# A change to a kernel

A Trainium2 kernel in raw Bass. Each change is traced through the code before it is run; then its result is given, and at the end why.

## The inputs

From the reference program:

~~~python
D_MODEL = 1024
BATCH = 1
SEQ = 1024
DEPTH = 1
CHUNK = 64
HG_HEADS = 4
HG_DK = 128
HG_DV = 128
HG_QK_W = HG_HEADS * HG_DK
HG_V_W = HG_HEADS * HG_DV
ATT_HEADS = 8
ATT_KV_HEADS = 2
ATT_GROUP = ATT_HEADS // ATT_KV_HEADS
ATT_DH = 64
ATT_Q_W = ATT_HEADS * ATT_DH
ATT_KV_W = ATT_KV_HEADS * ATT_DH
WINDOW = 128
WINDOW_CHUNKS = WINDOW // CHUNK
MIX_W = HG_V_W + ATT_Q_W
IN_WIDTHS = (HG_QK_W, HG_QK_W, HG_V_W, HG_V_W, ATT_Q_W, ATT_KV_W, ATT_KV_W)
IN_DIM = sum(IN_WIDTHS)
IN_SPLITS = tuple(sum(IN_WIDTHS[:i + 1]) for i in range(len(IN_WIDTHS) - 1))
N_BUCKETS = 32
MAX_DISTANCE = 128
N_GROUPS = 4
EXPERTS_PER_GROUP = 8
N_EXPERTS = N_GROUPS * EXPERTS_PER_GROUP
TOP_K = 2
D_EXPERT = 512
EXPERT_BLOCK = 256
ALPHA = (2.0 * DEPTH) ** 0.25
BETA = (8.0 * DEPTH) ** -0.25
EPS = 1e-5
kernel_name = "hybrid_hgrn2_swa_sink_hmoe_block"
_drawn_inputs = setup_inputs
def setup_inputs(seed: int = 0) -> dict:
    key = jax.random.key(seed)
    ks = jax.random.split(key, 24)
    L, D = DEPTH, D_MODEL
    def nrm(k, shape, scale):
        return jax.random.normal(k, shape, jnp.float32) * scale
    col_scale = jnp.concatenate([
        jnp.ones((2 * HG_QK_W,), jnp.float32), jnp.full((HG_V_W,), BETA, jnp.float32),
        jnp.ones((HG_V_W + ATT_Q_W + ATT_KV_W,), jnp.float32), jnp.full((ATT_KV_W,), BETA, jnp.float32)])
    return {
        "x": nrm(ks[0], (BATCH, SEQ, D), 1.0),
        "c": nrm(ks[1], (BATCH, D), 1.0),
        "w_in": nrm(ks[2], (L, D, IN_DIM), D ** -0.5) * col_scale,
        "b_in": nrm(ks[3], (L, IN_DIM), 0.02),
        "w_out": nrm(ks[4], (L, MIX_W, D), MIX_W ** -0.5) * BETA,
        "hg_lower": nrm(ks[5], (L + 1, HG_QK_W), 1.0),
        "hg_norm": 1.0 + nrm(ks[6], (L, HG_DV), 0.02),
        "attn_sinks": nrm(ks[7], (L, ATT_HEADS), 0.5),
        "rel_bias": nrm(ks[8], (N_BUCKETS, ATT_HEADS), 0.5),
        "ada_w": nrm(ks[9], (L, D, 6 * D), 0.5 * D ** -0.5),
        "ada_b": nrm(ks[10], (L, 6 * D), 0.02),
        "ln1_g": 1.0 + nrm(ks[11], (L, D), 0.02),
        "ln1_b": nrm(ks[12], (L, D), 0.02),
        "ln2_g": 1.0 + nrm(ks[13], (L, D), 0.02),
        "ln2_b": nrm(ks[14], (L, D), 0.02),
        "w_group": nrm(ks[15], (L, D, N_GROUPS), D ** -0.5),
        "b_group": nrm(ks[16], (L, N_GROUPS), 0.01),
        "w_sub": nrm(ks[17], (L, D, N_EXPERTS), D ** -0.5),
        "b_sub": nrm(ks[18], (L, N_EXPERTS), 0.01),
        "w1": nrm(ks[19], (L, N_EXPERTS, D, D_EXPERT), D ** -0.5),
        "w3": nrm(ks[20], (L, N_EXPERTS, D, D_EXPERT), D ** -0.5) * BETA,
        "w2": nrm(ks[21], (L, N_EXPERTS, D_EXPERT, D), D_EXPERT ** -0.5) * BETA,
    }
def setup_inputs(seed=0):
    import zlib
    import numpy as np
    out = dict(_drawn_inputs(seed))
    spreads = {}
    factors = {'b_in': 8.0,
     'hg_lower': 8.0,
     'hg_norm': 38.069,
     'attn_sinks': 64.0,
     'rel_bias': 8.0,
     'ada_b': 7.154,
     'ln1_g': 7.925,
     'ln1_b': 8.016,
     'ln2_g': 7.618,
     'ln2_b': 7.876,
     'b_group': 64.0,
     'b_sub': 64.0,
     'w_group': 5.041,
     'w_sub': 5.306,
     'w1': 4.964,
     'w3': 4.593,
     'w2': 4.613}
    for name, (base, spread) in spreads.items():
        noise = np.random.default_rng([zlib.crc32(name.encode()), seed]).standard_normal(out[name].shape)
        drawn = base * np.exp(spread * noise) if base else spread * noise
        out[name] = __import__('jax').numpy.asarray(drawn.astype(out[name].dtype))
    for name, factor in factors.items():
        out[name] = (out[name] * factor).astype(out[name].dtype)
    return out
~~~

## The kernel

This version passes the check below. Parts that the changes do not touch are left out, as marked.

~~~python
from contextlib import ExitStack
import numpy as np
import concourse.bass as bass
from concourse import mybir
P = 128
D = 1024
T = 1024
KD = D // P
NT = T // P
CHUNK = 64
HEADS = 4
HALF = 512
UNITS = HEADS * 2
LEVELS = [32, 16, 8, 4, 2, 1]
AH = 8
KVH = 2
GRP = 4
DH = 64
BAND = 192
DIFFS = 320
NE = 32
NG = 4
EPG = 8
DE = 512
MAX_BLOCKS = 48
COLS = MAX_BLOCKS + 2
ALPHA = 2.0 ** 0.25
EPS = 1e-5
NEG = -1.0e30
SLOT = 4096
OUTS = [((1, 1024, 1024), "float32")]
def block_kernel(nc, x, c, w_in, b_in_row, b_in_cols, w_out, hg_lower_cols, hg_norm, attn_sinks, rel_bias,
# ... lines 33 to 35 left out
    ALU, ACT, AX = mybir.AluOpType, mybir.ActivationFunctionType, mybir.AxisListType
    ctx = ExitStack()
    with ctx:
        def sb(name, shape, dt=f32):
            return ctx.enter_context(nc.sbuf_tensor(name, shape, dt))
        def sem(name):
            return ctx.enter_context(nc.semaphore(name))
        ring = sb("ring", [P, 6 * SLOT])
# ... lines 44 to 55 left out
        def slot(s):
            return ring[:, s * SLOT:(s + 1) * SLOT]
# ... lines 58 to 62 left out
        cut = [0]
        def part(n):
            cut[0] += n
            assert cut[0] <= 17792, cut[0]
            return area[:, cut[0] - n:cut[0]]
# ... lines 68 to 80 left out
        cut[0] = hg0
# ... lines 82 to 91 left out
        cut[0] = 0
# ... lines 93 to 102 left out
        before = part(9 * NE).rearrange("p (t e) -> p t e", t=9)
# ... lines 104 to 107 left out
        cut[0] = 0
# ... lines 109 to 113 left out
        yo = [part(D) for _ in range(2)]
        gt2, g2, b2 = part(D), part(D), part(D)
        ya = [ring[:, i * D:(i + 1) * D] for i in range(2)]
        yb = [ring[:, (2 + i) * D:(3 + i) * D] for i in range(2)]
        fo = [ring[:, (4 + i) * D:(5 + i) * D] for i in range(2)]
        at = [0]
        def bit(*shape):
            n = int(np.prod(shape))
            at[0] += n
            assert at[0] <= 1024
            v = small[:, at[0] - n:at[0]]
            if len(shape) == 2:
                v = v.rearrange("p (a b) -> p a b", a=shape[0])
            return v
# ... lines 128 to 158 left out
        blki = sb("blki", [P, 2, NT], i32)
        rowi = sb("rowi", [P, 2, NT], i32)
        addri = sb("addri", [P, 2, NT], i32)
        ebi = sb("ebi", [P, 48], i32)
        npi = sb("npi", [P, 2], i32)
        slot_tok = sb("slot_tok", [P, COLS], i32)
        pick = [sb(f"pick{i}", [P, 1], i32) for i in range(2)]
        ps = ctx.enter_context(nc.psum_tensor("ps", [P, 8 * 512], f32))
        def bank(b, n=1):
            return ps[:, b * 512:(b + n) * 512]
        diffs_d = nc.dram_tensor("diffs_d", [P, AH, DIFFS], f32).ap()
        gates_d = nc.dram_tensor("gates_d", [2, D], f32).ap()
        n2_d = nc.dram_tensor("n2_d", [T, D], f32).ap()
        table_d = nc.dram_tensor("table_d", [P * COLS, 1], i32).ap()
        y_d = nc.dram_tensor("y_d", [(MAX_BLOCKS + 2) * P, D], f32).ap()
        piece_in = [sem(f"piece_in{s}") for s in range(4)]
        consts_in, cols_in, rows_in, x_in = sem("consts_in"), sem("cols_in"), sem("rows_in"), [sem("x_in0"), sem("x_in1")]
        set_up, filled = sem("set_up"), sem("filled")
        cond_e, cond_ready = sem("cond_e"), sem("cond_ready")
        xn_ready, xt_done, xt_evac = sem("xn_ready"), sem("xt_done"), sem("xt_evac")
        ada_summed, mod_done, mod_read, row_out = sem("ada_summed"), sem("mod_done"), sem("mod_read"), sem("row_out")
        lowexp = sem("lowexp")
        rel_rows, trep_done, trep_read, diffs_out, bias_in, bias_ready = (
            sem("rel_rows"), sem("trep_done"), sem("trep_read"), sem("diffs_out"), sem("bias_in"), sem("bias_ready"))
        v_done, v_evac = sem("v_done"), sem("v_evac")
        z_done, z_act, z_dve, z_sig, q_dec = (sem(n) for n in ("z_done", "z_act", "z_dve", "z_sig", "q_dec"))
        var_ready, rstd_ready, rms_ready = sem("var_ready"), sem("rstd_ready"), sem("rms_ready")
        blocks_out, spare_out = sem("blocks_out"), sem("spare_out")
        row_ready, sa_clear = sem("row_ready"), sem("sa_clear")
# ... lines 188 to 199 left out
        w1_in, w3_in, w2_in = ([sem(f"{n}_in{b}") for b in range(2)] for n in ("w1", "w3", "w2"))
        pick_ready = sem("pick_ready")
        xg_in = [sem(f"xg_in{b}") for b in range(2)]
        xg_t, xT_evac, g_done, u2_done, silu_out, hid_ready, ht_done, ht_evac, y_done, y_act, y_dve = (sem(n) for n in (
            "xg_t", "xT_evac", "g_done", "u2_done", "silu_out", "hid_ready", "ht_done", "ht_evac", "y_done",
            "y_act", "y_dve"))
        y_out = [sem(f"y_out{b}") for b in range(2)]
        ya_in, yb_in = [sem("ya_in0"), sem("ya_in1")], [sem("yb_in0"), sem("yb_in1")]
        ys_read, fin_ready, fin_out = sem("ys_read"), sem("fin_ready"), [sem("fin_out0"), sem("fin_out1")]
        fin_rows = sem("fin_rows")
        v_chain, a_chain, p_chain = sem("v_chain"), sem("a_chain"), sem("p_chain")
        held = {0: ["ada0", "hi", "hf", "wo1"], 1: ["ada1", "kv", "hq"],
# ... lines 212 to 214 left out
        W_COL = {"hq": 0, "hf": 512, "hi": 1024, "hg": 1536, "aq": 2048, "kv": 2560}
        Z0 = 10
        Z_ALL = Z0 + 3 * UNITS
        def arrived(eng, name):
            s, n = place[name]
            eng.wait_ge(piece_in[s], 16 * n)
        def view(name, n=512):
            return slot(place[name][0])[:, 0:KD * n].rearrange("p (k f) -> p k f", k=KD)
# ... lines 223 to 226 left out
        def _(sp):
            def load(name, src, dst):
                s, n = place[name]
                sp.dma_start(dst, src).then_inc(piece_in[s], 16)
            def load_ada(n):
                load(f"ada{n}", ada_v[:, :, n * 512:(n + 1) * 512], view(f"ada{n}"))
            def load_z(name, n=512):
                load(name, w_in_v[:, :, W_COL[name]:W_COL[name] + n], view(name, n))
            for n in range(4):
                load_ada(n)
            sp.wait_ge(ada_summed, 1)
            load_z("hi")
            sp.wait_ge(ada_summed, 2)
            load_z("kv", 256)
            for n in range(4, 12):
                sp.wait_ge(ada_summed, n - 1)
                load_ada(n)
            sp.wait_ge(v_done, NT)
            load_z("hf")
            sp.wait_ge(ada_summed, 11)
            load_z("aq")
            sp.wait_ge(z_done, 2)
            load_z("hq")
            sp.wait_ge(ada_summed, 12)
            load_z("hg")
            sp.wait_ge(z_done, Z0)
            load("wo0", w_out[0, 0:512, :].rearrange("(m p) n -> p m n", p=P), slot(2).rearrange("p (m n) -> p m n", m=4))
            sp.wait_ge(z_done, Z_ALL - 2)
            wo1 = slot(0).rearrange("p (m n) -> p m n", m=4)
            for g in range(KVH):
                rows = w_out[0, 512 + g * 256:768 + g * 256, :].rearrange("(j p) n -> p j n", p=DH)
                sp.dma_start(wo1[g * DH:(g + 1) * DH, :, :], rows).then_inc(piece_in[0], 16)
            sp.wait_ge(plan_ready, 1)
            pairs = sp.value_load(npi[0:1, 0:1], min_val=1, max_val=MAX_BLOCKS // 2)
            with sp.Fori(0, pairs) as i:
                for b in range(2):
                    j = i * 2 + b
                    e = sp.value_load(ebi[0:1, bass.ds(j, 1)], min_val=0, max_val=NE - 1)
                    sp.wait_ge(g_done, j + 1)
                    sp.dma_start(slot(3 * b), w1[0][bass.ds(e, 1)].rearrange("o (p k) f -> (o p) (k f)", p=P)).then_inc(w1_in[b], 16)
                    sp.wait_ge(u2_done, j + 1)
                    sp.dma_start(slot(3 * b + 1), w3[0][bass.ds(e, 1)].rearrange("o (p k) f -> (o p) (k f)", p=P)).then_inc(w3_in[b], 16)
                    sp.wait_ge(y_done, j * 2)
                    sp.dma_start(slot(3 * b + 2), w2[0][bass.ds(e, 1)].rearrange("o (p k) f -> (o p) (k f)", p=P)).then_inc(w2_in[b], 16)
        @block.gpsimd
        def _(pool):
            nc.gpsimd.memset(ones[:], 1.0).then_inc(set_up, 1)
            nc.gpsimd.memset(keep[:], 1.0).then_inc(filled, 1)
            nc.gpsimd.memset(slot_tok[:], 0).then_inc(set_up, 1)
            nc.gpsimd.memset(eps, EPS)
            nc.gpsimd.memset(mean[:], 1.0 / P).then_inc(set_up, 1)
            pool.wait_ge(filled, 1)
            nc.gpsimd.memset(keep[:].rearrange("p (c s) -> p c s", s=CHUNK)[:, :, 0:1], 0.0).then_inc(set_up, 1)
            pool.wait_ge(set_up, 4)
            pool.dma_start(table_d.rearrange("(p j) o -> p (j o)", p=P), slot_tok[:]).then_inc(table_out, 16)
            pool.wait_ge(trep_read, AH)
            pool.dma_start(diffs_d, trep).then_inc(diffs_out, 16)
            pool.wait_ge(diffs_out, 16)
            skewed = bass.AP(tensor=diffs_d.tensor, offset=P - 1, ap=[[AH * DIFFS - 1, P], [DIFFS, AH], [1, BAND]])
            pool.dma_start(bias, skewed).then_inc(bias_in, 16)
            for r in range(4):
# ... lines 288 to 291 left out
            for ch in range(2):
                for t in range(NT):
                    nc.gpsimd.indirect_dma_start(
                        out=table_d, out_offset=bass.IndirectOffsetOnAxis(ap=addri[:, ch, t:t + 1], axis=0),
                        in_=tokens[:, t:t + 1], in_offset=None).then_inc(scattered, 16)
            pool.wait_ge(scattered, 16 * 2 * NT)
            pool.dma_start(slot_tok[:], table_d.rearrange("(p j) o -> p (j o)", p=P)).then_inc(table_in, 16)
            pool.wait_ge(table_in, 16)
            for b in range(2):
                pool.wait_ge(n2_out[b], 16 * NT // 2)
            def gather(b):
                nc.gpsimd.indirect_dma_start(
                    out=xg[b], out_offset=None, in_=n2_d,
                    in_offset=bass.IndirectOffsetOnAxis(ap=pick[b][:, 0:1], axis=0)).then_inc(xg_in[b], 16)
            pool.wait_ge(plan_ready, 1)
            pairs = pool.value_load(npi[0:1, 0:1], min_val=1, max_val=MAX_BLOCKS // 2)
            picks = pool.alloc_register("picks")
            pool.reg_mov(picks, 2)
            nc.gpsimd.tensor_copy(pick[0][:], slot_tok[:, 0:1]).then_inc(pick_ready, 1)
            pool.wait_ge(pick_ready, 1)
            gather(0)
            pool.wait_ge(fin_rows, 16 * 3)
            with pool.Fori(pairs, MAX_BLOCKS // 2 + 1) as i:
                for b in range(2):
                    pool.dma_start(y_d[bass.ds((i * 2 + b) * P, P), :], gt2).then_inc(spare_out, 16)
            with pool.Fori(0, pairs) as i:
                for b in range(2):
                    nb = 1 - b
                    j = i * 2 + b
                    pool.wait_ge(xg_t, j)
                    if nb == 0:
                        pool.wait_ge(xg_in[0], i * 16 + 16)
                    else:
                        pool.wait_ge(xg_in[1], i * 16)
                    nc.gpsimd.tensor_copy(pick[nb][:], slot_tok[:, bass.ds(j + 1, 1)]).then_inc(pick_ready, 1)
                    pool.wait_ge(pick_ready, picks)
                    pool.reg_add(picks, picks, 1)
                    gather(nb)
            pool.wait_ge(blocks_out, 1)
            for t in range(NT):
                if t >= 2:
                    pool.wait_ge(ys_read, t - 1)
                for ch, (buf, got) in enumerate(((ya, ya_in), (yb, yb_in))):
                    nc.gpsimd.indirect_dma_start(
                        out=buf[t % 2], out_offset=None, in_=y_d,
                        in_offset=bass.IndirectOffsetOnAxis(ap=sloti[:, ch, t:t + 1], axis=0)).then_inc(got[t % 2], 16)
        @block.scalar
        def _(act):
            n_link = [0]
            def link(ins):
                n_link[0] += 1
                ins.then_inc(a_chain, 1)
                act.wait_ge(a_chain, n_link[0])
            n_norm = [0]
            def root(s):
                n_norm[0] += 1
                act.wait_ge(var_ready, n_norm[0])
                link(nc.scalar.activation(rstd[:, s, :], mv[:, s, 1:2], ACT.Ln, bias=eps))
                nc.scalar.activation(rstd[:, s, :], rstd[:, s, :], ACT.Exp, scale=-0.5).then_inc(rstd_ready, 1)
            def evac_x(t):
                act.wait_ge(xt_done, t + 1)
                for k in range(KD):
                    last = nc.scalar.activation(hT[:, k, t * P:(t + 1) * P],
                                                bank(4 + 2 * (t % 2), 2)[:, k * P:(k + 1) * P], ACT.Identity,
                                                bias=modc[:, 0, k:k + 1], scale=modc[:, 1, k:k + 1])
                last.then_inc(xt_evac, 1)
            def sigmoid(z, col, dst, sem_out):
                act.wait_ge(z_done, z + 1)
                nc.scalar.activation(dst, bank(z % 2), ACT.Exp, bias=nbcols[:, col:col + 1], scale=-1.0).then_inc(z_act, 1)
                act.wait_ge(z_act, z + 1)
                link(nc.scalar.activation(dst, dst, ACT.Ln, bias=ones[:, 0:1]))
                nc.scalar.activation(dst, dst, ACT.Exp, scale=-1.0).then_inc(sem_out, 1)
# ... lines 364 to 400 left out
            for z in range(Z0):
                act.wait_ge(z_done, z + 1)
                half = z % 2
                dst = kT[:, half * HALF:(half + 1) * HALF] if z < 2 else mixT[:, 4 + (z - 2) // 2, half * HALF:(half + 1) * HALF]
                col = 20 if z < 2 else 16 + (z - 2) // 2
                nc.scalar.activation(dst, bank(z % 2), ACT.Identity, bias=bcols[:, col:col + 1]).then_inc(z_act, 1)
            def attn_exp(n):
                act.wait_ge(s_shift, n + 1)
                lo = CHUNK if n < 2 else 0
                v = sa_all[n % 2][:, 64:].rearrange("p (h k) -> p h k", h=GRP)[:, :, lo:]
                nc.scalar.activation(v, v, ACT.Exp)
                nc.scalar.activation(esink[:, n % 2, :], esink[:, n % 2, :], ACT.Exp).then_inc(p_exp, 1)
            def attn_evac(n):
                i, g = n // 2, n % 2
                act.wait_ge(pt_done, n + 1)
                last = nc.scalar.activation(pto, bank(4), ACT.Copy)
                if i:
                    last = nc.scalar.activation(ptp[CHUNK:P, :], bank(5)[CHUNK:P, 0:GRP * CHUNK], ACT.Copy)
                last.then_inc(pt_evac, 1)
            def attn_out(n):
                i, g = n // 2, n % 2
                act.wait_ge(o_done, n + 1)
                nc.scalar.activation(mixT[g * DH:(g + 1) * DH, 4:8, i * P:(i + 1) * P],
                                     bank(4)[g * DH:(g + 1) * DH, :].rearrange("p (j t) -> p j t", j=GRP),
                                     ACT.Copy).then_inc(o_evac, 1)
            def exp_level(u, lv):
                act.wait_ge(e_in, 6 * u + lv + 1)
                nc.scalar.activation(ebuf[lv % 2], ebuf[lv % 2], ACT.Exp).then_inc(e_out, 1)
            act.wait_ge(row_out, 16 * 4)
            for period in range(UNITS + 1):
                u = period - 1
                for part3 in range(3):
# ... lines 433 to 437 left out
                    if u >= 0:
# ... lines 439 to 450 left out
                        elif part3 == 1:
# ... lines 452 to 454 left out
                            nc.scalar.activation(kdT, bank(7), ACT.Copy).then_inc(kdt_evac, 1)
                        else:
                            act.wait_ge(ho_done, u + 1)
                            nc.scalar.activation(sq, bank(6), ACT.Square).then_inc(sq_ready, 1)
# ... lines 459 to 496 left out
            act.wait_ge(rexp_in, 1)
            nc.scalar.activation(gexp, gexp, ACT.Exp).then_inc(rexp_out, 1)
            act.wait_ge(rexp_in, 2)
            nc.scalar.activation(ex, ex, ACT.Exp).then_inc(rexp_out, 1)
            act.wait_ge(plan_ready, 1)
            for dst, src in ((gt2, gates_d[1:2, :]), (g2, ln2_g), (b2, ln2_b)):
                act.dma_start(dst, src.broadcast_to([P, D])).then_inc(fin_rows, 16)
            pairs = act.value_load(npi[0:1, 0:1], min_val=1, max_val=MAX_BLOCKS // 2)
            def evac_block(b, count):
                act.wait_ge(xg_t, count)
                for k in range(KD):
                    last = nc.scalar.activation(xT[b][:, k * P:(k + 1) * P], bank(0, 2)[:, k * P:(k + 1) * P],
                                                ACT.Identity, bias=modc[:, 3, k:k + 1], scale=modc[:, 4, k:k + 1])
                last.then_inc(xT_evac, 1)
            evac_block(0, 1)
            with act.Fori(0, pairs) as i:
                for b in range(2):
                    j = i * 2 + b
                    act.wait_ge(g_done, j + 3)
                    act.wait_ge(hid_ready, j)
                    nc.scalar.activation(sl[b], bank(2), ACT.Silu).then_inc(silu_out, 1)
                    evac_block(1 - b, j + 2)
                    act.wait_ge(y_done, j * 2 + 3)
                    act.wait_ge(y_out[b], i * 16)
                    nc.scalar.activation(yo[b][:, 0:HALF], bank(6), ACT.Copy).then_inc(y_act, 1)
                    act.wait_ge(y_act, j + 1)
                    act.wait_ge(y_dve, j + 1)
                    act.dma_start(y_d[bass.ds(j * P, P), :], yo[b]).then_inc(y_out[b], 16)
            for t in range(NT):
                root(0)
                act.wait_ge(fin_ready, t + 1)
                act.dma_start(out[0, t * P:(t + 1) * P, :], fo[t % 2]).then_inc(fin_out[t % 2], 16)
            for b in range(2):
                act.wait_ge(fin_out[b], 16 * NT // 2)
        @block.vector
        def _(dve):
            n_link = [0]
            def link(ins):
                n_link[0] += 1
                ins.then_inc(v_chain, 1)
                dve.wait_ge(v_chain, n_link[0])
            V = nc.vector
            n_norm = [0]
            def normalise(src, dst, s, done=None):
                V.bn_stats(stats[:, s, 0:6], src[:, 0:512])
                link(V.bn_stats(stats[:, s, 6:12], src[:, 512:1024]))
                V.bn_aggr(mv[:, s, :], stats[:, s, :]).then_inc(var_ready, 1)
                n_norm[0] += 1
                dve.wait_ge(var_ready, n_norm[0])
                dve.wait_ge(rstd_ready, n_norm[0])
                ins = V.tensor_scalar(dst, src, mv[:, s, 0:1], rstd[:, s, :], ALU.subtract, ALU.mult)
                if done is None:
                    link(ins)
                else:
                    ins.then_inc(done, 1)
            def layer_norm1(t):
                dve.wait_ge(x_in[t % 2], 16 * (t // 2 + 1))
                if t >= 2:
                    dve.wait_ge(xt_done, t - 1)
                normalise(xin[t % 2], xn[t % 2], t % 2, xn_ready)
            def ada_sum(n):
                arrived(dve, f"ada{n}")
                if n >= 2:
                    dve.wait_ge(mod_done, n - 1)
                a, w = acc[n % 2], view(f"ada{n}")
                link(V.tensor_scalar(a, w[:, 0, :], cond[:, 0:1], None, ALU.mult))
                for k in range(1, KD):
                    ins = V.scalar_tensor_tensor(a, w[:, k, :], cond[:, k:k + 1], a, ALU.mult, ALU.add)
                    if k < KD - 1:
                        link(ins)
                ins.then_inc(ada_summed, 1)
            def take_row(r):
                dve.wait_ge(mod_done, (5, 6, 11, 12)[r])
                if r:
                    dve.wait_ge(row_out, 16 * r)
                V.tensor_copy(rowbuf, bank(3)).then_inc(row_ready, 1)
# ... lines 573 to 619 left out
            def attn_shift(n):
                i, g = n // 2, n % 2
                lo = CHUNK if i == 0 else 0
                v = sa_all[n % 2][:, 64:].rearrange("p (h k) -> p h k", h=GRP)[:, :, lo:]
                src = bank(2, 2).rearrange("p (h k) -> p h k", h=GRP)[:, :, lo:BAND]
# ... lines 625 to 633 left out
            def attn_divide(n):
                i = n // 2
                lo = CHUNK if i == 0 else 0
                v = sa_all[n % 2][:, 64:].rearrange("p (h k) -> p h k", h=GRP)[:, :, lo:]
                dve.wait_ge(p_exp, n + 1)
                link(V.tensor_reduce(sums[:, n % 2, :], v, AX.X, ALU.add))
                link(V.tensor_tensor(sums[:, n % 2, :], sums[:, n % 2, :], esink[:, n % 2, :], ALU.add))
                link(V.reciprocal(rden[:, n % 2, :], sums[:, n % 2, :]))
                V.tensor_tensor(v, v, rden[:, n % 2, :, None].broadcast_to([P, GRP, BAND - lo]), ALU.mult).then_inc(p_ready, 1)
            def halves(buf, w):
                v = buf.rearrange("p (n two w) -> p n two w", two=2, w=w)
                return v[:, :, 0, :], v[:, :, 1, :]
            def level_exponent(u, lv):
                w = LEVELS[lv]
                lo, hi = halves(bcum, w)
                elo, ehi = halves(ebuf[lv % 2], w)
                ref = lo[:, :, w - 1:w].broadcast_to([P, HALF // (2 * w), w])
                if lv == 1:
                    dve.wait_ge(scanned, u + 1)
                V.tensor_tensor(elo, ref, lo, ALU.subtract)
                V.tensor_tensor(ehi, hi, ref, ALU.subtract).then_inc(e_in, 1)
            def level_factors(u, lv):
                w = LEVELS[lv]
                klo, _ = halves(kbuf, w)
                _, qhi = halves(qbuf[u % 2], w)
                elo, ehi = halves(ebuf[lv % 2], w)
                xlo, xhi = halves(xbuf[lv % 2], w)
                dve.wait_ge(e_out, 6 * u + lv + 1)
                if lv >= 2:
                    dve.wait_ge(gram_done, 7 * u + lv)
                V.tensor_tensor(xlo, klo, elo, ALU.mult)
                V.tensor_tensor(xhi, qhi, ehi, ALU.mult).then_inc(x_ready, 1)
            def take_gram(u, s):
                dve.wait_ge(gram_done, 7 * u + s + 1)
                g = bank(6 + s % 2).rearrange("p (i t) -> p i t", i=4)
                sc = score.rearrange("p (i t) -> p i t", i=4)
                if s == 0:
                    V.tensor_tensor(sc, g, ident[:, None, :].broadcast_to([P, 4, P]), ALU.mult).then_inc(gram_read, 1)
                else:
                    dve.wait_ge(gram_read, 7 * u + s)
                    V.copy_predicated(sc, masks[:, None, s * P:(s + 1) * P].broadcast_to([P, 4, P]), g).then_inc(gram_read, 1)
            for period in range(UNITS + 1):
                u = period - 1
                h, half = u // 2, u % 2
                for part3 in range(3):
# ... lines 679 to 720 left out
                    if u >= 0 and part3 == 2:
                        dve.wait_ge(u_done, u + 1)
                        upd = bank(6, 2).rearrange("p (o c v) -> p c o v", o=2, c=4)
                        if half == 0:
                            link(V.memset(state[:, 0, :], 0.0))
                        else:
                            link(V.tensor_copy(state[:, 0, :], carry))
                        for cc in range(7):
# ... lines 729 to 735 left out
                    if period < UNITS and part3:
                        z = Z0 + n
                        ph, phalf = period // 2, period % 2
                        dst = qbuf[period % 2] if part3 == 1 else mixT[:, ph, phalf * HALF:(phalf + 1) * HALF]
                        col = (0 if part3 == 1 else 12) + ph
                        dve.wait_ge(z_sig, n + 1)
                        V.scalar_tensor_tensor(dst, bank(z % 2), bcols[:, col:col + 1], dst, ALU.add, ALU.mult).then_inc(z_dve, 1)
# ... lines 743 to 818 left out
            link(V.tensor_tensor(blkcmp[0:1], iota48[0:1, :, None].broadcast_to([1, 48, NE]),
                                 bend[0:1, None, :].broadcast_to([1, 48, NE]), ALU.is_ge))
            link(V.tensor_reduce(ebf[0:1], blkcmp[0:1], AX.X, ALU.add))
            link(V.tensor_scalar(ebf[0:1], ebf[0:1], float(NE - 1), None, ALU.min))
            link(V.tensor_copy(ebi[0:1], ebf[0:1]))
            link(V.tensor_scalar(cnt[0:1, 0:1], bend[0:1, NE - 1:NE], 1.0, None, ALU.add))
            link(V.tensor_copy(npi[0:1, 1:2], cnt[0:1, 0:1]))
            link(V.tensor_scalar(npi[0:1, 0:1], npi[0:1, 1:2], 1, None, ALU.arith_shift_right))
            link(V.tensor_copy(cnt[0:1, 1:2], npi[0:1, 0:1]))
            link(V.tensor_scalar(cnt[0:1, 1:2], cnt[0:1, 1:2], -1.0, float(MAX_BLOCKS // 2 + 1), ALU.mult, ALU.add))
            V.tensor_copy(npi[0:1, 1:2], cnt[0:1, 1:2]).then_inc(plan_ready, 1)
            dve.wait_ge(plan_ready, 1)
            pairs = dve.value_load(npi[0:1, 0:1], min_val=1, max_val=MAX_BLOCKS // 2)
            spare = dve.value_load(npi[0:1, 1:2], min_val=1, max_val=MAX_BLOCKS // 2)
            with dve.Fori(0, pairs) as i:
                for b in range(2):
                    j = i * 2 + b
                    dve.wait_ge(u2_done, j + 3)
                    dve.wait_ge(silu_out, j + 1)
                    V.tensor_tensor(hid[b], sl[b], bank(3), ALU.mult).then_inc(hid_ready, 1)
                    dve.wait_ge(ht_done, j + 1)
                    V.tensor_copy(hidT[b], bank(4)).then_inc(ht_evac, 1)
                    dve.wait_ge(y_done, j * 2 + 4)
                    dve.wait_ge(y_out[b], i * 16)
                    V.tensor_copy(yo[b][:, HALF:D], bank(7)).then_inc(y_dve, 1)
            for b in range(2):
                dve.wait_ge(y_out[b], pairs * 16)
            dve.wait_ge(y_done, pairs * 4 + 2)
            dve.wait_ge(xg_in[0], pairs * 16 + 16)
            dve.wait_ge(spare_out, spare * 32)
            V.memset(stats[:, 0, 0:1], 0.0).then_inc(blocks_out, 1)
            dve.wait_ge(fin_rows, 16 * 3)
            for t in range(NT):
                a, b_, f = ya[t % 2], yb[t % 2], fo[t % 2]
                dve.wait_ge(ya_in[t % 2], 16 * (t // 2 + 1))
                dve.wait_ge(yb_in[t % 2], 16 * (t // 2 + 1))
                if t >= 2:
                    dve.wait_ge(fin_out[t % 2], 16 * (t // 2))
                link(V.tensor_scalar(a, a, wa[:, t:t + 1], None, ALU.mult))
                link(V.scalar_tensor_tensor(f, b_, wb[:, t:t + 1], a, ALU.mult, ALU.add))
                V.tensor_tensor(f, f, gt2, ALU.mult).then_inc(ys_read, 1)
                dve.wait_ge(ys_read, t + 1)
                link(V.scalar_tensor_tensor(f, x2[:, t, :], ALPHA, f, ALU.mult, ALU.add))
# ... lines 862 to 865 left out
        def _(pe):
            M = nc.tensor.matmul
            def transposes(src, dst, n, step):
                v = src.rearrange("p (d k) -> p k d", k=step)
                for k in range(n):
                    last = nc.tensor.transpose(dst[:, k * P:(k + 1) * P], v[:, k, :], ident)
                return last
            def transpose_x(t):
                pe.wait_ge(xn_ready, t + 1)
                if t >= 2:
                    pe.wait_ge(xt_evac, t - 1)
                transposes(xn[t % 2], bank(4 + 2 * (t % 2), 2), KD, KD).then_inc(xt_done, 1)
            def reduce_mod(n):
                pe.wait_ge(ada_summed, n + 1)
                kind, half = n // 2, n % 2
                if kind in (2, 5):
# ... lines 882 to 885 left out
                    last = M(bank(3), lhsT=ones[0:1, :], rhs=adarow[0:1, r * 512:(r + 1) * 512], start=False, stop=True)
                else:
                    v = acc[n % 2].rearrange("p (m k) -> p k m", k=KD)
                    for k in range(KD):
# ... lines 890 to 921 left out
            def z_free(z):
                if z >= 2:
                    pe.wait_ge(z_act, z - 1)
                    turn = z - 2 - Z0
                    if turn >= 1:
                        pe.wait_ge(z_dve, 2 * (turn // 3) + turn % 3)
            def z_steps(z, stationary, half, ks):
                for k in ks:
                    last = M(bank(z % 2), lhsT=stationary[:, k], rhs=hT[:, k, half * HALF:(half + 1) * HALF],
                             start=(k == 0), stop=(k == KD - 1))
                if ks[-1] == KD - 1:
                    last.then_inc(z_done, 1)
            for z in range(Z0):
                z_free(z)
                if z < 2:
                    st = view("kv", 256)[:, :, 0:P]
                else:
                    if z == 2:
                        arrived(pe, "aq")
# ... lines 941 to 945 left out
            def attn_scores(n):
                i, g = n // 2, n % 2
                pe.wait_ge(z_act, Z0)
                if n:
                    pe.wait_ge(sa_read, n)
                base, lo = g * DH, (CHUNK if i == 0 else 0)
                for j in range(GRP):
                    last = M(bank(2, 2)[:, j * 256 + lo:j * 256 + BAND],
                             lhsT=mixT[base:base + DH, 4 + j, i * P:(i + 1) * P],
                             rhs=kT[base:base + DH, i * P - CHUNK + lo:(i + 1) * P], start=True, stop=True)
                last.then_inc(s_done, 1)
# ... lines 957 to 969 left out
            def attn_values(n):
                i, g = n // 2, n % 2
                pe.wait_ge(pt_evac, n + 1)
                base = g * DH
                o = bank(4)[base:base + DH, :]
                last = M(o, lhsT=vtok[:, i, 512 + base:512 + base + DH], rhs=pto, start=True, stop=(i == 0))
                if i:
                    last = M(o.rearrange("p (j t) -> p j t", j=GRP)[:, :, 0:CHUNK],
                             lhsT=vtok[CHUNK:P, i - 1, 512 + base:512 + base + DH],
                             rhs=ptp[CHUNK:P, :].rearrange("p (j t) -> p j t", j=GRP), start=False, stop=True)
                last.then_inc(o_done, 1)
            def gram(u, s):
                a, b = (kbuf, qbuf[u % 2]) if s == 0 else (xbuf[(s - 1) % 2],) * 2
                if s == 0:
                    pe.wait_ge(f_ready, u + 1)
                    pe.wait_ge(z_dve, 2 * u + 1)
                else:
                    pe.wait_ge(x_ready, 6 * u + s)
                if s >= 2:
# ... lines 989 to 995 left out
            def decayed_keys(u):
                pe.wait_ge(kd_ready, u + 1)
                pe.wait_ge(gram_read, 7 * u + 6)
                for i in range(4):
                    last = nc.tensor.transpose(bank(7)[:, i * P:(i + 1) * P], kdec[:, i * P:(i + 1) * P], ident)
                last.then_inc(kdt_done, 1)
            def state_updates(u):
                h, half = u // 2, u % 2
                pe.wait_ge(kdt_evac, u + 1)
                pe.wait_ge(gram_read, 7 * u + 7)
                for cc in range(8):
                    i, r = cc // 2, (cc % 2) * CHUNK
                    last = M(bank(6 + cc % 2)[:, i * P:(i + 1) * P], lhsT=kdT[r:r + CHUNK, i * P:(i + 1) * P],
                             rhs=vtok[r:r + CHUNK, half * 4 + i, h * P:(h + 1) * P], start=True, stop=True)
                last.then_inc(u_done, 1)
            def head_product(u):
                h, half = u // 2, u % 2
                pe.wait_ge(st_ready, u + 1)
                pe.wait_ge(q_dec, u + 1)
                for i in range(4):
                    o = bank(6)[:, i * P:(i + 1) * P]
                    M(o, lhsT=vtok[:, half * 4 + i, h * P:(h + 1) * P], rhs=score[:, i * P:(i + 1) * P], start=True, stop=False,
                      skip_group_check=True)
                    for cc in (2 * i, 2 * i + 1):
                        last = M(bank(6)[:, cc * CHUNK:(cc + 1) * CHUNK], lhsT=state[:, cc, :], rhs=qdec[:, cc * CHUNK:(cc + 1) * CHUNK],
                                 start=False, stop=True, skip_group_check=True)
                last.then_inc(ho_done, 1)
            def mean_square(u):
                pe.wait_ge(sq_ready, u + 1)
                M(bank(7), lhsT=mean[:], rhs=sq, start=True, stop=True).then_inc(ms_done, 1)
# ... lines 1026 to 1076 left out
                    pe.wait_ge(mix_read, t - 1)
                for half in range(2):
                    for m in range(8):
                        last = M(bank(2 * (t % 2) + half), lhsT=mixT[:, m, t * P:(t + 1) * P],
                                 rhs=wo[m // 4][:, m % 4, half * HALF:(half + 1) * HALF], start=(m == 0), stop=(m == 7))
                last.then_inc(mix_done, 1)
                if t:
                    route(t - 1)
            route(NT - 1)
            pe.wait_ge(onehots, 1)
            M(bank(0)[:, 0:NT * NE], lhsT=tri, rhs=ohsum, start=True, stop=False)
            M(bank(0)[:, 0:NT * NE], lhsT=ones[:], rhs=before[:, 0:NT, :], start=False, stop=True)
            M(bank(1)[:, 0:NE], lhsT=ones[:], rhs=before[:, NT, :], start=True, stop=True).then_inc(ranked, 1)
            pe.wait_ge(plan_ready, 1)
            for done in (g_done, u2_done, y_done):
                pe.sem_inc(done, 2)
            pairs = pe.value_load(npi[0:1, 0:1], min_val=1, max_val=MAX_BLOCKS // 2)
            pe.wait_ge(xg_in[0], 16)
            transposes(xg[0], bank(0, 2), KD, KD).then_inc(xg_t, 1)
            with pe.Fori(0, pairs) as i:
                for b in range(2):
                    j = i * 2 + b
                    nb = 1 - b
                    w1v, w3v = (slot(3 * b + s).rearrange("p (k f) -> p k f", k=KD) for s in range(2))
                    w2v = slot(3 * b + 2).rearrange("p (k f) -> p k f", k=4)
                    pe.wait_ge(xT_evac, j + 1)
                    pe.wait_ge(silu_out, j)
                    pe.wait_ge(w1_in[b], i * 16 + 16)
                    for k in range(KD):
                        last = M(bank(2), lhsT=xT[b][:, k * P:(k + 1) * P], rhs=w1v[:, k, :], start=(k == 0), stop=(k == KD - 1))
                    last.then_inc(g_done, 1)
                    pe.wait_ge(hid_ready, j)
                    pe.wait_ge(w3_in[b], i * 16 + 16)
                    for k in range(KD):
                        last = M(bank(3), lhsT=xT[b][:, k * P:(k + 1) * P], rhs=w3v[:, k, :], start=(k == 0), stop=(k == KD - 1))
                    last.then_inc(u2_done, 1)
                    pe.wait_ge(xg_in[nb], i * 16 + (16 if b == 0 else 32))
                    transposes(xg[nb], bank(0, 2), KD, KD).then_inc(xg_t, 1)
                    pe.wait_ge(hid_ready, j + 1)
                    transposes(hid[b], bank(4), 4, 4).then_inc(ht_done, 1)
                    pe.wait_ge(ht_evac, j + 1)
                    pe.wait_ge(w2_in[b], i * 16 + 16)
                    pe.wait_ge(y_act, j)
                    for k in range(4):
                        last = M(bank(6), lhsT=hidT[b][:, k * P:(k + 1) * P], rhs=w2v[:, k, 0:HALF], start=(k == 0), stop=(k == 3))
                    last.then_inc(y_done, 1)
                    pe.wait_ge(y_dve, j)
                    for k in range(4):
                        last = M(bank(7), lhsT=hidT[b][:, k * P:(k + 1) * P], rhs=w2v[:, k, HALF:D], start=(k == 0), stop=(k == 3))
                    last.then_inc(y_done, 1)
def constants():
    i = np.arange(P)
    f = np.zeros((P, 2 * P + 56), np.float32)
    f[:, :P] = np.eye(P)
    f[:, P:2 * P] = i[:, None] < i[None, :]
    f[:, 2 * P:2 * P + 48] = np.arange(48)
    f[:, 2 * P + 48:] = np.arange(8) * P
    m = np.zeros((P, 7, P), np.int32)
    for n, w in enumerate(LEVELS):
        m[:, n + 1] = ((i[:, None] // (2 * w) == i[None, :] // (2 * w)) & (i[:, None] % (2 * w) < w)
                       & (i[None, :] % (2 * w) >= w))
# ... lines 1138 to 1145 left out
def kernel(**inputs):
# ... lines 1147 to 1153 left out
    order = np.arange(w_in.shape[2])
# ... lines 1155 to 1167 left out
    for name, a in given.items():
        arrays[f"in_{name}"] = a
        args.append(nc.dram_tensor(f"in_{name}", a.shape, mybir.dt.from_np(a.dtype), kind="ExternalInput").ap())
    args.append(nc.dram_tensor("out_0", OUTS[0][0], mybir.dt.float32, kind="ExternalOutput").ap())
# ... lines 1172 to 1175 left out
~~~

## The check

Each version is built for the chip and then run in the instruction-level simulator with its race detector on. The run must end, and the outputs must be finite and agree with the reference within bounds. A version can fail by a data race, a semaphore race, a deadlock, NaN or inf, wrong values, a read of memory that it has not written, or a refusal by the build. The simulator fills memory that was never written with NaN and refuses most reads of bytes that still belong to an earlier tile.

## Change 1, to the kernel above

~~~diff
--- before.py
+++ after.py
@@ -170,7 +170,7 @@
         gates_d = nc.dram_tensor("gates_d", [2, D], f32).ap()
         n2_d = nc.dram_tensor("n2_d", [T, D], f32).ap()
         table_d = nc.dram_tensor("table_d", [P * COLS, 1], i32).ap()
-        y_d = nc.dram_tensor("y_d", [(MAX_BLOCKS + 2) * P, D], f32).ap()
+        y_d = nc.dram_tensor("y_d", [(MAX_BLOCKS + 4) * P, D], f32).ap()
         piece_in = [sem(f"piece_in{s}") for s in range(4)]
         consts_in, cols_in, rows_in, x_in = sem("consts_in"), sem("cols_in"), sem("rows_in"), [sem("x_in0"), sem("x_in1")]
         set_up, filled = sem("set_up"), sem("filled")
@@ -266,7 +266,7 @@
                     sp.dma_start(slot(3 * b), w1[0][bass.ds(e, 1)].rearrange("o (p k) f -> (o p) (k f)", p=P)).then_inc(w1_in[b], 16)
                     sp.wait_ge(u2_done, j + 1)
                     sp.dma_start(slot(3 * b + 1), w3[0][bass.ds(e, 1)].rearrange("o (p k) f -> (o p) (k f)", p=P)).then_inc(w3_in[b], 16)
-                    sp.wait_ge(y_done, j * 2)
+                    sp.wait_ge(y_done, j * 2 + 1)
                     sp.dma_start(slot(3 * b + 2), w2[0][bass.ds(e, 1)].rearrange("o (p k) f -> (o p) (k f)", p=P)).then_inc(w2_in[b], 16)
         @block.gpsimd
         def _(pool):
@@ -306,27 +306,24 @@
             pool.wait_ge(plan_ready, 1)
             pairs = pool.value_load(npi[0:1, 0:1], min_val=1, max_val=MAX_BLOCKS // 2)
             picks = pool.alloc_register("picks")
-            pool.reg_mov(picks, 2)
-            nc.gpsimd.tensor_copy(pick[0][:], slot_tok[:, 0:1]).then_inc(pick_ready, 1)
-            pool.wait_ge(pick_ready, 1)
-            gather(0)
+            pool.reg_mov(picks, 3)
+            for b in range(2):
+                nc.gpsimd.tensor_copy(pick[b][:], slot_tok[:, b:b + 1]).then_inc(pick_ready, 1)
+                pool.wait_ge(pick_ready, b + 1)
+                gather(b)
             pool.wait_ge(fin_rows, 16 * 3)
             with pool.Fori(pairs, MAX_BLOCKS // 2 + 1) as i:
                 for b in range(2):
                     pool.dma_start(y_d[bass.ds((i * 2 + b) * P, P), :], gt2).then_inc(spare_out, 16)
             with pool.Fori(0, pairs) as i:
                 for b in range(2):
-                    nb = 1 - b
                     j = i * 2 + b
-                    pool.wait_ge(xg_t, j)
-                    if nb == 0:
-                        pool.wait_ge(xg_in[0], i * 16 + 16)
-                    else:
-                        pool.wait_ge(xg_in[1], i * 16)
-                    nc.gpsimd.tensor_copy(pick[nb][:], slot_tok[:, bass.ds(j + 1, 1)]).then_inc(pick_ready, 1)
+                    pool.wait_ge(xg_t, j + 1)
+                    pool.wait_ge(xg_in[b], i * 16 + 16)
+                    nc.gpsimd.tensor_copy(pick[b][:], slot_tok[:, bass.ds(j + 2, 1)]).then_inc(pick_ready, 1)
                     pool.wait_ge(pick_ready, picks)
                     pool.reg_add(picks, picks, 1)
-                    gather(nb)
+                    gather(b)
             pool.wait_ge(blocks_out, 1)
             for t in range(NT):
                 if t >= 2:
@@ -508,19 +505,24 @@
                     last = nc.scalar.activation(xT[b][:, k * P:(k + 1) * P], bank(0, 2)[:, k * P:(k + 1) * P],
                                                 ACT.Identity, bias=modc[:, 3, k:k + 1], scale=modc[:, 4, k:k + 1])
                 last.then_inc(xT_evac, 1)
+            act.wait_ge(fin_rows, 16 * 3)
+            for b in range(2):
+                act.dma_start(y_d[(MAX_BLOCKS + 2 + b) * P:(MAX_BLOCKS + 3 + b) * P, :], gt2).then_inc(y_out[b], 16)
+            for free in (silu_out, y_act):
+                act.sem_inc(free, 1)
             evac_block(0, 1)
             with act.Fori(0, pairs) as i:
                 for b in range(2):
                     j = i * 2 + b
                     act.wait_ge(g_done, j + 3)
-                    act.wait_ge(hid_ready, j)
+                    act.wait_ge(hid_ready, j + 1)
                     nc.scalar.activation(sl[b], bank(2), ACT.Silu).then_inc(silu_out, 1)
                     evac_block(1 - b, j + 2)
-                    act.wait_ge(y_done, j * 2 + 3)
-                    act.wait_ge(y_out[b], i * 16)
+                    act.wait_ge(y_done, j * 2 + 4)
+                    act.wait_ge(y_out[b], i * 16 + 16)
                     nc.scalar.activation(yo[b][:, 0:HALF], bank(6), ACT.Copy).then_inc(y_act, 1)
-                    act.wait_ge(y_act, j + 1)
-                    act.wait_ge(y_dve, j + 1)
+                    act.wait_ge(y_act, j + 2)
+                    act.wait_ge(y_dve, j + 2)
                     act.dma_start(y_d[bass.ds(j * P, P), :], yo[b]).then_inc(y_out[b], 16)
             for t in range(NT):
                 root(0)
@@ -830,21 +832,24 @@
             dve.wait_ge(plan_ready, 1)
             pairs = dve.value_load(npi[0:1, 0:1], min_val=1, max_val=MAX_BLOCKS // 2)
             spare = dve.value_load(npi[0:1, 1:2], min_val=1, max_val=MAX_BLOCKS // 2)
+            for free in (hid_ready, y_dve):
+                dve.sem_inc(free, 1)
             with dve.Fori(0, pairs) as i:
                 for b in range(2):
                     j = i * 2 + b
                     dve.wait_ge(u2_done, j + 3)
-                    dve.wait_ge(silu_out, j + 1)
+                    dve.wait_ge(silu_out, j + 2)
                     V.tensor_tensor(hid[b], sl[b], bank(3), ALU.mult).then_inc(hid_ready, 1)
                     dve.wait_ge(ht_done, j + 1)
                     V.tensor_copy(hidT[b], bank(4)).then_inc(ht_evac, 1)
-                    dve.wait_ge(y_done, j * 2 + 4)
-                    dve.wait_ge(y_out[b], i * 16)
+                    dve.wait_ge(y_done, j * 2 + 5)
+                    dve.wait_ge(y_out[b], i * 16 + 16)
                     V.tensor_copy(yo[b][:, HALF:D], bank(7)).then_inc(y_dve, 1)
             for b in range(2):
-                dve.wait_ge(y_out[b], pairs * 16)
-            dve.wait_ge(y_done, pairs * 4 + 2)
-            dve.wait_ge(xg_in[0], pairs * 16 + 16)
+                dve.wait_ge(y_out[b], pairs * 16 + 16)
+            dve.wait_ge(y_done, pairs * 4 + 3)
+            for b in range(2):
+                dve.wait_ge(xg_in[b], pairs * 16 + 16)
             dve.wait_ge(spare_out, spare * 32)
             V.memset(stats[:, 0, 0:1], 0.0).then_inc(blocks_out, 1)
             dve.wait_ge(fin_rows, 16 * 3)
@@ -1088,8 +1093,8 @@
             M(bank(0)[:, 0:NT * NE], lhsT=ones[:], rhs=before[:, 0:NT, :], start=False, stop=True)
             M(bank(1)[:, 0:NE], lhsT=ones[:], rhs=before[:, NT, :], start=True, stop=True).then_inc(ranked, 1)
             pe.wait_ge(plan_ready, 1)
-            for done in (g_done, u2_done, y_done):
-                pe.sem_inc(done, 2)
+            for done, n in ((g_done, 2), (u2_done, 2), (y_done, 3)):
+                pe.sem_inc(done, n)
             pairs = pe.value_load(npi[0:1, 0:1], min_val=1, max_val=MAX_BLOCKS // 2)
             pe.wait_ge(xg_in[0], 16)
             transposes(xg[0], bank(0, 2), KD, KD).then_inc(xg_t, 1)
@@ -1100,27 +1105,27 @@
                     w1v, w3v = (slot(3 * b + s).rearrange("p (k f) -> p k f", k=KD) for s in range(2))
                     w2v = slot(3 * b + 2).rearrange("p (k f) -> p k f", k=4)
                     pe.wait_ge(xT_evac, j + 1)
-                    pe.wait_ge(silu_out, j)
+                    pe.wait_ge(silu_out, j + 1)
                     pe.wait_ge(w1_in[b], i * 16 + 16)
                     for k in range(KD):
                         last = M(bank(2), lhsT=xT[b][:, k * P:(k + 1) * P], rhs=w1v[:, k, :], start=(k == 0), stop=(k == KD - 1))
                     last.then_inc(g_done, 1)
-                    pe.wait_ge(hid_ready, j)
+                    pe.wait_ge(hid_ready, j + 1)
                     pe.wait_ge(w3_in[b], i * 16 + 16)
                     for k in range(KD):
                         last = M(bank(3), lhsT=xT[b][:, k * P:(k + 1) * P], rhs=w3v[:, k, :], start=(k == 0), stop=(k == KD - 1))
                     last.then_inc(u2_done, 1)
                     pe.wait_ge(xg_in[nb], i * 16 + (16 if b == 0 else 32))
                     transposes(xg[nb], bank(0, 2), KD, KD).then_inc(xg_t, 1)
-                    pe.wait_ge(hid_ready, j + 1)
+                    pe.wait_ge(hid_ready, j + 2)
                     transposes(hid[b], bank(4), 4, 4).then_inc(ht_done, 1)
                     pe.wait_ge(ht_evac, j + 1)
                     pe.wait_ge(w2_in[b], i * 16 + 16)
-                    pe.wait_ge(y_act, j)
+                    pe.wait_ge(y_act, j + 1)
                     for k in range(4):
                         last = M(bank(6), lhsT=hidT[b][:, k * P:(k + 1) * P], rhs=w2v[:, k, 0:HALF], start=(k == 0), stop=(k == 3))
                     last.then_inc(y_done, 1)
-                    pe.wait_ge(y_dve, j)
+                    pe.wait_ge(y_dve, j + 1)
                     for k in range(4):
                         last = M(bank(7), lhsT=hidT[b][:, k * P:(k + 1) * P], rhs=w2v[:, k, HALF:D], start=(k == 0), stop=(k == 3))
                     last.then_inc(y_done, 1)
~~~

### Trace

1. The hunks in diff order.
 - `y_d` grows from 50 to 52 blocks of `P` rows.
 - SP: the `w2` load waits on `y_done` at `j * 2 + 1`.
 - Pool: `picks` starts at 3. Both `pick`/`xg` buffers are filled before the loop, and the loop then gathers column `j + 2` into `xg[b]`.
 - ACT: waits for `fin_rows`, then issues two DMAs from `gt2` to `y_d` blocks 50 and 51 on `y_out`. It adds 1 to `silu_out` and `y_act`. Six thresholds move.
 - DVE: adds 1 to `hid_ready` and `y_dve`. Thresholds move, and the tail waits on both `xg_in`.
 - PE: the `y_done` seed is 3. Waits on `silu_out`, `hid_ready`, `y_act` and `y_dve` rise by one.

2. Bounds. `pairs` is at most 24, so `j` is at most 47 and `slot_tok[:, bass.ds(j + 2, 1)]` reaches column 49 of `COLS = 50`. The seed rows are 50*128 to 52*128 and end exactly at `(MAX_BLOCKS + 4) * P`. The spare loop reaches `i = 24`, blocks 48 and 49, so it does not touch the seeds. Column contents: `slot_tok` was zeroed, written to `table_d`, scattered into and reloaded under `table_in`, so every column holds a written index.

3. Gather data. Block 0 goes to `xg[0]`, block 1 to `xg[1]`, and trip `j` fetches block `j + 2` into `xg[j % 2]`.
 - PE's transpose before the loop waits `xg_in[0]` at 16, which is block 0.
 - Trip 0: `xg_in[1] >= 16`, block 1.
 - Trip 1: `xg_in[0] >= 32`, block 2, fetched on Pool trip 0.
 - Trip 2 (`i = 1`, `b = 0`): `xg_in[1] >= 32`, block 3, fetched on Pool trip 1.
 - Last trip, `i = pairs - 1`, `b = 1`: `xg_in[0] >= pairs*16 + 16`, which equals `1 + pairs` gathers.
 The unchanged PE thresholds fit the deeper prefetch.

4. Is `xg[b]` overwritten while PE still reads it? Pool trip `j` replaces block `j`. The pre-loop transpose raises `xg_t` to 1 for block 0, and PE trip `j` raises it to `j + 2` for block `j + 1`. `pool.wait_ge(xg_t, j + 1)` is therefore exactly "block `j` has been transposed". The increment rides on the last transpose, and the Trainium skill's TensorE page has matmuls complete in program order. Closed by that line.

5. Can two gathers be in flight on one semaphore? The DMA page warns that intermediate counts of overlapping DMAs prove nothing. Before the second gather on `xg_in[b]`, Pool waits `i * 16 + 16`: 16 at `i = 0`, 32 at `i = 1`. This is the full count of all earlier gathers on that buffer. The same wait shows that the DMA has finished reading `pick[b]` before `tensor_copy` rewrites it.

6. `pick_ready`. The initial copies wait for 1 and 2, trip 0 waits for 3 through `picks`, and the register then rises by 1 per trip. The last trip waits `2 * pairs + 2`, equal to the copies made. Closed.

7. Does the early `gather(1)` touch memory in use? It formerly followed `pool.wait_ge(fin_rows, 48)`; now it follows only `plan_ready`, the `n2_out` waits and `gather(0)`. The lines placing `xg` are left out, so its exact neighbours cannot be named. The lost wait covers three ACT DMAs into `gt2`, `g2` and `b2`, themselves issued right after `plan_ready`, each with its own `part(D)`. The DVE routing work ends with the increment of `plan_ready`. PE's `ranked` product and ACT's `ex` feed that chain. Nothing printed uses routing scratch after `plan_ready`.

8. Expert PE/ACT/DVE counts, trip 0.
 - ACT silu: `hid_ready >= 1` from the DVE seed, `g_done >= 3` from seed 2 plus bank 2's product.
 - DVE: `silu_out >= 2`, seed plus silu; `u2_done >= 3`.
 - PE `hid_ready >= 2` before transposing `hid[0]`, which is seed plus product.
 - ACT reads bank 6 at `y_done >= 4`: seed 3 plus first half. DVE reads bank 7 at 5: both halves.
 - ACT's store waits `y_act >= 2` and `y_dve >= 2`, both halves of `yo[0]`.
 Trip 5: bank 6 needs 3 + 10 + 1 = 14 = `5*2 + 4`, and bank 7 needs 15. Last trip `j = 2*pairs - 1`: the final `y_done` is `3 + 4*pairs`, and the DVE tail waits precisely that.

9. Bank reuse. PE bank 2 on trip `j` needs silu `j - 1`: 1 + `j`, as printed. Bank 3 needs `hid_ready` 1 + `j`. Bank 6 needs `y_act >= j + 1` and bank 7 needs `y_dve >= j + 1`, the previous evacuations plus seed. Each PSUM handover keeps its exact meaning.

10. Weight slots. For trip `j`, `w2` replaces block `j - 2`, so `j - 1` blocks must be finished: 3 + 2(`j` - 1) = `2j + 1`. For `j = 2` that is 5, block 0 done. For `j = 0` and 1 the seed of 3 suffices. The seed precedes any PE wait that needs weights, so SP cannot be stranded.

11. `y_out`. Each seed gives 16. Trip `i` requires `i*16 + 16`, meaning seed plus `i` stores, before either half of `yo[b]` is written and before another store is issued. At most one DMA per semaphore is outstanding. The total is `16 + pairs*16`, matching the tail. The seed's source is `gt2`, which ACT waited for with `fin_rows` at the full 48; it is written before the read and never rewritten. Final gathers from `y_d` follow `blocks_out`, after both totals.

12. Can a seed be confused with a real increment? Real `silu_out` number 1 needs `g_done >= 3`, which follows PE's wait for `silu_out >= 1`. Real `hid_ready` needs `silu_out >= 2`, after ACT's wait. Real `y_act` needs `y_done >= 4`, after PE's wait for `y_act >= 1`. Real `y_dve` needs 5, after PE's `y_dve >= 1`. Real `y_done` needs `w2_in[0]`, after SP's first wait. Seeds are standalone sequencer increments, and they only state that buffers start free.

13. Deadlock at start. DVE and PE seed right after `plan_ready`. ACT seeds after `fin_rows`, which depends only on its own three DMAs. ACT's `evac_block(0, 1)` needs `gather(0)`, which precedes Pool's own `fin_rows` wait. PE trip 0 then needs `silu_out >= 1`, already issued. No cycle appears. The added tail wait on `xg_in[1]`, `pairs*16 + 16`, equals its `1 + pairs` gathers. The last two gathers are unread but complete before the final phase.

14. Weighing. All counts agree at the first, a middle and the last trip. The riskiest new access is the gather of block `j + 2` over `xg[b]`, closed by `pool.wait_ge(xg_t, j + 1)` with `pool.wait_ge(xg_in[b], i * 16 + 16)`. The residual doubt is the unseen placement of `xg[1]` and how the detector treats the extra seeds. The forecast is a pass.

Verdict before the run: it passes the check (chance of passing: 90 in 100).

### Result

The version passed the check.

## Why change 1 passed

A near version failed with a data race:

~~~text
RaceCondition: Single-core race (core 0)
WRITE(y_d) without proper synchronization with prior op WRITE(y_d) that updates y_out0 to 16, but this WRITE only waited on y_out0 >= 0. Both are SDMA packets (numbered per (queue, engine) ring, over the whole run, in the order their producers registered them): prior is packets on HWDGE queue of Activation (qActDynamicHW) engines 0,1,2,3,4,5,6,7,8,9,10,11,12,13,14,15 (#51 on engine 0); current is packets on SWDGE queue 0 (qPoolDynamic) engines 0,1,2,3,4,5,6,7,8,9,10,11,12,13,14,15 (#38 on engine 0): different DMA queues, and nothing but a waited semaphore orders packets across queues. Remedy:  [cut]
[cut]
~~~

From that version to this one:

~~~diff
--- before.py
+++ after.py
@@ -171,5 +171,5 @@
         n2_d = nc.dram_tensor("n2_d", [T, D], f32).ap()
         table_d = nc.dram_tensor("table_d", [P * COLS, 1], i32).ap()
-        y_d = nc.dram_tensor("y_d", [(MAX_BLOCKS + 2) * P, D], f32).ap()
+        y_d = nc.dram_tensor("y_d", [(MAX_BLOCKS + 4) * P, D], f32).ap()
         piece_in = [sem(f"piece_in{s}") for s in range(4)]
         consts_in, cols_in, rows_in, x_in = sem("consts_in"), sem("cols_in"), sem("rows_in"), [sem("x_in0"), sem("x_in1")]
@@ -508,5 +508,5 @@
             act.wait_ge(fin_rows, 16 * 3)
             for b in range(2):
-                act.dma_start(y_d[(MAX_BLOCKS + b) * P:(MAX_BLOCKS + b + 1) * P, :], gt2).then_inc(y_out[b], 16)
+                act.dma_start(y_d[(MAX_BLOCKS + 2 + b) * P:(MAX_BLOCKS + 3 + b) * P, :], gt2).then_inc(y_out[b], 16)
             for free in (silu_out, y_act):
                 act.sem_inc(free, 1)
~~~

The seed stores are where this breaks most easily. Before the expert loop ACT issues two DMAs from `gt2` into `y_d`, only to bring `y_out[b]` to 16. Pool's loop `pool.Fori(pairs, MAX_BLOCKS // 2 + 1)` also writes `gt2` into `y_d`. Its last trip is `i = 24`, so it fills blocks 48 and 49. Pool never waits on `y_out`.

The near version aimed the seeds at `MAX_BLOCKS + b`, which is blocks 48 and 49 again. The message names that: a WRITE of `y_d` from `qPoolDynamic` waited only on `y_out0 >= 0`, against a prior WRITE on `qActDynamicHW` that updates `y_out0` to 16. Both engines wait for `fin_rows`, but that orders neither store against the other.

Here `(MAX_BLOCKS + 2 + b) * P` puts the seeds in blocks 50 and 51, and `(MAX_BLOCKS + 4) * P` makes those rows exist. Expert stores reach block 47 at most, so the seeds meet no other write. The deciding rule is in the message, that only a waited semaphore orders packets across queues; the DMA page agrees that the ordering a kernel author has is the completion semaphore. Both near-version writers carried the same `gt2` values; what a chip would have shown is not run.

The trace in hindsight. The forecast was right. Step 2 decided it: the spare loop ends at blocks 48 and 49, and the seeds take 50 and 51. Step 14 named the gather over `xg[b]` as the riskiest access instead; its waits do close.

Step 1 is false in "Six thresholds move": ACT changes five, on `hid_ready`, `y_done`, `y_out`, `y_act` and `y_dve`. Step 7 is false in "it follows only `plan_ready`, the `n2_out` waits and `gather(0)`": the early gather also follows the waits on `scattered`, `table_in` and `pick_ready`. Step 13 is false in "The last two gathers are unread": PE's last trip transposes block `2*pairs` from `xg[0]`, as step 3's last wait implies, so only the gather of block `2*pairs + 1` into `xg[1]` is unread.

Step 7 rested on left-out lines for the place of `xg`. The pass settles, in the simulator, that doubt and the one about how the detector treats the added seeds.

To carry over. When a dummy DMA is added only to pre-load a completion semaphore, work out the exact destination rows and compare them with every other queue's writes to that tensor, including the last trip of a padding loop.
